# A change to a kernel

A Trainium2 kernel in raw Bass. Each change is traced through the code before it is run; then its result is given, and at the end why.

## The inputs

From the reference program:

~~~python
D_MODEL = 1024
BATCH = 1
SEQ = 256
DEPTH = 2
HEAD_DIM = 64
ROT_DIM = HEAD_DIM // 4
ROPE_THETA = 500000.0
NORM_EPS = 1e-6
Q_BLOCK = 128
D_FF = 2816
NEG_INF = -1e30
A_GROUPS = 4
A_CHUNK = 128
A_WIDTH = A_GROUPS * HEAD_DIM
B_HEADS = 12
B_KV_HEADS = 3
B_WIDTH = B_HEADS * HEAD_DIM
B_KV_WIDTH = B_KV_HEADS * HEAD_DIM
CMP_LEN = 32
CMP_STRIDE = 16
CMP_HIDDEN = 256
SLC_BLOCK = 64
SLC_TOPN = 8
WINDOW = 512
N_BRANCH = 3
FORCE_SCORE = 1e4
C_HEADS = 8
C_WIDTH = C_HEADS * HEAD_DIM
IDX_HEADS = 4
IDX_DIM = 32
IDX_ROT = IDX_DIM // 4
DSA_TOPK = 256
D_HEADS = 8
D_WIDTH = D_HEADS * HEAD_DIM
MOBA_BLOCK = 256
MOBA_TOPK = 3
EVEN_SPLITS = (2 * A_WIDTH, B_WIDTH) + (B_KV_WIDTH,) * 6 + (B_HEADS * N_BRANCH,)
ODD_SPLITS = (C_WIDTH, HEAD_DIM, HEAD_DIM, IDX_HEADS * IDX_DIM, IDX_DIM, IDX_HEADS, D_WIDTH, D_WIDTH, D_WIDTH)
EVEN_IN = sum(EVEN_SPLITS)
ODD_IN = sum(ODD_SPLITS)
MIX_OUT = A_WIDTH + B_WIDTH
N_EVEN = (DEPTH + 1) // 2
N_ODD = DEPTH // 2
DEPTH_2 = 1
def setup_inputs(seed=0):
    out = dict(first_inputs(seed))
    for name, value in second_inputs(seed + 1).items():
        if name != "x":
            out[name + "_2"] = value
    return out
def setup_inputs(seed=0):
    import zlib
    import numpy as np
    out = dict(_drawn_inputs(seed))
    spreads = {}
    factors = {'ev_cmp_pos_k': 4.312,
     'g_mix_2': 3.409,
     'w1_2': 3.445,
     'w2_2': 3.109,
     'a0_2': 3.999,
     'k_k_2': 62.1,
     'k_a_2': 2.902,
     'lnx_g_2': 58.16,
     'lnx_b_2': 40.218,
     'b_rgate_2': 34.49,
     'b_igate_2': 18.587,
     'g_ffn_2': 2.749,
     'b_rg_2': 6.04,
     'b_re_2': 27.786,
     'g_final_2': 28.014,
     'conv_b_2': 7.695,
     'b_ada_f_2': 3.105}
    for name, (base, spread) in spreads.items():
        noise = np.random.default_rng([zlib.crc32(name.encode()), seed]).standard_normal(out[name].shape)
        drawn = base * np.exp(spread * noise) if base else spread * noise
        out[name] = jnp.asarray(drawn.astype(out[name].dtype))
    for name, factor in factors.items():
        out[name] = (out[name] * factor).astype(out[name].dtype)
    return out
~~~

## The kernel

This version passes the check below. Parts that the changes do not touch are left out, as marked.

~~~python
from contextlib import ExitStack
import numpy as np
import concourse.bass as bass
from concourse import mybir
ALU = mybir.AluOpType
ACT = mybir.ActivationFunctionType
F32 = mybir.dt.float32
F32R = mybir.dt.float32r
I32 = mybir.dt.int32
U32 = mybir.dt.uint32
AX = mybir.AxisListType
P = 128
# ... lines 13 to 15 left out
RING = 4
SLOT = 2048
# ... lines 18 to 102 left out
    def wait_ge(self, sem, value):
        if self.seen.get(id(sem), 0) < value:
            self.seen[id(sem)] = value
            self.eng.wait_ge(sem, value)
    def up(self, sem):
        self.count[id(sem)] = self.count.get(id(sem), 0) + 1
        self.last = (sem, self.count[id(sem)])
        return sem, 1
    def own(self):
        if self.last is not None:
            self.wait_ge(*self.last)
# ... lines 114 to 119 left out
def split_tables(order):
    slots = [i for i, k in enumerate(order) if k[0] in SPLIT_TAGS]
    place, before, user, cyc = [], [], {}, 0
    for i in slots:
        cyc = (cyc + 1) % SRING
        if order[i][0] == "win2" and cyc < 2:
            cyc = 2
        if order[i][0] == "wout2":
            cyc = order[i][1]
# ... lines 129 to 132 left out
def build(nc, W, S, K, XI, POS, OUT):
    with ExitStack() as ctx:
        def sb(name, shape, dt=F32):
            return ctx.enter_context(nc.sbuf_tensor(name, shape, dt))
        def signals(names):
            return [ctx.enter_context(nc.semaphore(n)) for n in names.split()]
        order, rows = slot_order(), weight_rows()
        WE = W[rows.index(("moea", 0)):len(rows)].rearrange("(e x) p n -> e x p n", x=3)
        split_slots, split_place, split_before = split_tables(order)
        at = {order[i]: n for n, i in enumerate(split_slots)}
        ring = sb("ring", [P, RING, SLOT])
# ... lines 144 to 152 left out
        SQ = sb("SQ", [P, 8, T])
# ... lines 154 to 157 left out
        acc = sb("acc", [P, 2, 256])
        with ExitStack() as c2:
            AR = c2.enter_context(nc.sbuf_tensor("AR", [P, NAR], F32))
# ... lines 161 to 183 left out
        ps = ctx.enter_context(nc.psum_tensor("ps", [P, 8, 512], F32))
        d_pos, d_x, d_cons, d_cols, d_mats, d_out = signals("d_pos d_x d_cons d_cols d_mats d_out")
        d_ring = signals("d_ring0 d_ring1 d_ring2 d_ring3")
        (v_own,) = signals("v_own")
        a_wh, v_wl, p_raw = signals("a_wh v_wl p_raw")
        a_sq, p_ss, a_rms, v_xn, a_hh, v_hl, v_eps = signals("a_sq p_ss a_rms v_xn a_hh v_hl v_eps")
        v_sq, v_rs, v_gu = signals("v_sq v_rs v_gu")
        p_gu, a_silu, v_mul, a_ah, v_al, p_dn, p_res, v_x = signals("p_gu a_silu v_mul a_ah v_al p_dn p_res v_x")
        v_ada, p_ada, v_mod, a_tab, v_tab = signals("v_ada p_ada v_mod a_tab v_tab")
        p_pt, v_z, a_z, p_hT, a_hT, v_hT = signals("p_pt v_z a_z p_hT a_hT v_hT")
# ... lines 194 to 200 stand in the diff
        g_xb, p_w2, v_w2, a_w2, v_sh, v_cv = signals("g_xb p_w2 v_w2 a_w2 v_sh v_cv")
        p_gr, a_gr, v_mx, p_l1, a_l1, p_l2, a_l2 = signals("p_gr a_gr v_mx p_l1 a_l1 p_l2 a_l2")
        p_pp, p_tm, v_tm, a_tm, v_pb, p_gm, v_gm4, v_tt = signals("p_pp p_tm v_tm a_tm v_pb p_gm v_gm4 v_tt")
        p_n1, a_n1, p_n2, v_n2, a_av, a_wt, p_sa, v_sa, a_sa, v_un = signals("p_n1 a_n1 p_n2 v_n2 a_av a_wt p_sa v_sa a_sa v_un")
        a_gm, p_un, v_ya, v_mg, a_mh, v_ml = signals("a_gm p_un v_ya v_mg a_mh v_ml")
        v_yc, a_ys, v_yv, a_yr, v_yn, p_yt = signals("v_yc a_ys v_yv a_yr v_yn p_yt")
        v_wk, a_wk, p_wk = signals("v_wk a_wk p_wk")
        (v_ev,) = signals("v_ev")
        p_mr, v_mr, a_mr, g_mr = signals("p_mr v_mr a_mr g_mr")
        p_xt, a_xh, v_xl, p_xs, a_xs, v_xs, a_xw = signals("p_xt a_xh v_xl p_xs a_xs v_xs a_xw")
        p_th, v_oa, a_os, v_os = signals("p_th v_oa a_os v_os")
        d_md = signals("d_md0 d_md1")
# ... lines 213 to 220 left out
        ident = KC("ident")
# ... lines 222 to 232 left out
            def get(n):
                for sg_ in segs:
                    if sg_[1] - sg_[0] >= n:
                        sg_[0] += n
                        return AR[:, sg_[0] - n:sg_[0]]
                raise AssertionError((n, segs))
            return get
        raw_slots = [i for i, k in enumerate(order) if k[0] in ("cmpk", "cmpv", "pb", "pa")]
        def slot_read(n):
            if order[n][0] == "ada":
                return v_ada, order[n][1] + 1
            if order[n][0] in ("moea", "moeb"):
                return v_wl, len(split_slots) + n - order.index(("moea", 0)) + 1
            if n in split_slots:
                return v_wl, split_slots.index(n) + 1
            return p_raw, raw_slots.index(n) + 1
        def place_read(n):
            k = order[split_slots[n]]
            tag, u = k[0], k[1]
            if tag[:-1] in FFNS:
                f = FFNS.index(tag[:-1])
# ... lines 254 to 262 left out
            return p_pr, 4 * ("evout", "odout", "wout2").index(tag) + u + 1
        def ring_at(n):
            return d_ring[n % RING], 16 * (n // RING + 1)
# ... lines 266 to 269 left out
        def act_split(act, q, *ns):
            for n in ns:
                i = split_slots[n]
                for c in range(4):
                    if c == 0:
                        q.wait_ge(*ring_at(i))
                        if split_before[n] is not None:
                            q.wait_ge(*place_read(split_before[n]))
                    act.activation(hi(n)[:, c * 512:c * 512 + 512], ring[:, i % RING, c * 512:c * 512 + 512], ACT.Copy).then_inc(*q.up(a_wh))
        def dve_split(v, q, *ns):
            for n in ns:
                i = split_slots[n]
                for c in range(4):
                    s = slice(c * 512, c * 512 + 512)
                    q.wait_ge(a_wh, 4 * n + c + 1)
                    ins = v.tensor_tensor(lo(n)[:, s], ring[:, i % RING, s], hi(n)[:, s].bitcast(F32), ALU.subtract)
# ... lines 286 to 298 left out
        def act_norm(act, q, tag, x, between=(), nextf=ACT.Silu):
            n = NORM[tag]
            for i in range(4):
                q.wait_ge(*x(i))
                act.activation(SQ[:, 2 * i:2 * i + 2, :], XT[:, 2 * i:2 * i + 2, :], ACT.Square).then_inc(*q.up(a_sq))
# ... lines 304 to 310 left out
            act.activation(RS[:, :], ps[:, 7, 0:T], ACT.Sqrt, scale=1.0 / D, bias=epsc).then_inc(*q.up(a_rms))
            act.activation(warm2, KC("ones", 0, 1), nextf)
            if tag in SPLIT_NORM:
                for i in range(4):
                    q.wait_ge(v_xn, 4 * NORMED[tag] + i + 1)
                    act.activation(HH[:, 2 * i:2 * i + 2, :], SQ[:, 2 * i:2 * i + 2, :], ACT.Copy).then_inc(*q.up(a_hh))
        def dve_norm(v, q, tag, gain, shift=None, out=None, between=()):
# ... lines 318 to 322 left out
            v.reciprocal(RS[:, :], RS[:, :]).then_inc(*q.up(v_own))
            for i in range(5):
# ... lines 325 to 333 left out
                if i and tag in SPLIT_NORM:
                    j = 2 * i - 2
                    q.wait_ge(a_hh, 4 * SPLIT_NORM[tag] + i)
                    v.tensor_tensor(HL[:, j:j + 2, :], SQ[:, j:j + 2, :], HH[:, j:j + 2, :].bitcast(F32), ALU.subtract).then_inc(*q.up(v_hl))
# ... lines 338 to 350 left out
        def act_two_norms(act, q, x):
            for i in range(4):
                q.wait_ge(*x(i))
                act.activation(SQ[:, 2 * i:2 * i + 2, :], XT[:, 2 * i:2 * i + 2, :], ACT.Square).then_inc(*q.up(a_sq))
# ... lines 355 to 359 left out
            act.activation(RS[:, :], ps[:, 7, 0:T], ACT.Sqrt, scale=1.0 / D, bias=epsc).then_inc(*q.up(a_rms))
            q.wait_ge(v_sq, 20)
            act.activation(R2, R2, ACT.Sqrt, scale=1.0 / D, bias=epsc).then_inc(*q.up(a_rms))
            for i in range(4):
                q.wait_ge(v_xn, i + 1)
                act.activation(HH[:, 2 * i:2 * i + 2, :], SQ[:, 2 * i:2 * i + 2, :], ACT.Copy).then_inc(*q.up(a_hh))
        def dve_two_norms(v, q, gain, shift):
            v.tensor_tensor(g12, gain, C("nf"), ALU.mult).then_inc(*q.up(v_own))
            q.wait_ge(a_rms, 7)
            v.reciprocal(RS[:, :], RS[:, :]).then_inc(*q.up(v_own))
# ... lines 370 to 375 left out
            v.reciprocal(R2, R2).then_inc(*q.up(v_own))
# ... lines 377 to 379 left out
            for i in range(5):
                if i < 4:
                    for k in (2 * i, 2 * i + 1):
                        v.scalar_tensor_tensor(out=SQ[:, k, :], in0=XT[:, k, :], scalar=g12[:, k:k + 1], in1=R2, op0=ALU.mult, op1=ALU.mult).then_inc(*q.up(v_own))
# ... lines 384 to 386 left out
                if i:
                    j = 2 * i - 2
                    q.wait_ge(a_hh, 4 * SPLIT_NORM["mix2"] + i)
                    v.tensor_tensor(HL[:, j:j + 2, :], SQ[:, j:j + 2, :], HH[:, j:j + 2, :].bitcast(F32), ALU.subtract).then_inc(*q.up(v_hl))
# ... lines 391 to 404 left out
        def act_late_norm(act, q, tag, x, gain, before=(), between=(), columns=False):
# ... lines 406 to 413 left out
            for i in range(4):
                act.activation(SQ[:, 2 * i:2 * i + 2, :], XT[:, 2 * i:2 * i + 2, :], ACT.Square).then_inc(*q.up(a_sq))
# ... lines 416 to 419 left out
            if columns:
                act.activation(RC, ps[:, 7, 0:2], ACT.Sqrt, scale=1.0 / D, bias=epsc).then_inc(*q.up(a_rms))
            else:
                act.activation(RS[:, :], ps[:, 7, 0:T], ACT.Sqrt, scale=1.0 / D, bias=epsc).then_inc(*q.up(a_rms))
# ... lines 424 to 431 left out
        def dve_late_norm(v, q, tag, before=(), between=(), columns=False):
# ... lines 433 to 435 left out
            for w in (4, 2, 1):
                q.own()
                v.tensor_tensor(SQ[:, 0:w, :], SQ[:, 0:w, :], SQ[:, w:2 * w, :], ALU.add).then_inc(*q.up(v_sq))
# ... lines 439 to 441 left out
            v.reciprocal(r, r).then_inc(*q.up(v_rs))
# ... lines 443 to 548 left out
        def dve_ada(v, q, g):
            w = ring[:, order.index(("ada", g)) % RING, :].rearrange("p (k n) -> p k n", k=8)
            a = acc[:, g % 2, :]
            q.wait_ge(*ring_at(order.index(("ada", g))))
# ... lines 553 to 581 left out
        def dve_tables(v, q):
# ... lines 583 to 591 left out
            v.tensor_scalar(kk_, ang, float(1 / (2 * np.pi)), None, ALU.mult).then_inc(*q.up(v_own))
# ... lines 593 to 610 left out
            v.tensor_scalar(kk_, kk_, -1.0, float(np.pi / 2), ALU.mult, ALU.add).then_inc(*q.up(v_tab))
        def dve_softplus(v, q):
# ... lines 613 to 620 left out
            v.reciprocal(sp[:, 3], sp[:, 3]).then_inc(*q.up(v_own))
# ... lines 622 to 638 left out
        def act_softplus(act, q):
            q.wait_ge(v_tab, 2)
            act.activation(sp[:, 2], sp[:, 1], ACT.Exp, scale=-1.0).then_inc(*q.up(a_tab))
# ... lines 642 to 654 left out
        def pe_proj_tok(pe, q, tag, bank, side, tiles):
            t0, norm, ncol, banks = TILES[tag]
            for t in range(tiles):
# ... lines 658 to 660 left out
                else:
                    q.wait_ge((v_z, a_z)[t % 2], t0 // 2 + t // 2 - 1)
# ... lines 663 to 666 left out
        def act_proj_tile(act, q, tag, t, Z):
# ... lines 668 to 672 left out
            act.activation(Z[:, 1, 512 * g:512 * g + w], ps[:, banks[t], 0:w], ACT.Copy, scale=RC[:, 1:2]).then_inc(*q.up(a_z))
# ... lines 674 to 679 left out
        def dve_proj_tile(v, q, tag, t, Z):
# ... lines 681 to 685 left out
            v.tensor_scalar(Z[:, 0, 512 * g:512 * g + w], ps[:, banks[t], 0:w], RC[:, 0:1], None, ALU.mult).then_inc(*q.up(v_z))
# ... lines 687 to 692 left out
        def z_done(q, stage, n=5):
            q.wait_ge(v_z, 5 * stage + n)
            q.wait_ge(a_z, 5 * stage + n)
        def copied(q, g):
            q.wait_ge(*((v_hT, (g + 1) // 2) if g % 2 else (a_hT, g // 2 + 1)))
# ... lines 698 to 701 left out
        def pe_heads(pe, q, blocks, g0, banks, rows=128):
            for i in range(0, len(blocks), 4):
# ... lines 704 to 709 left out
                m.then_inc(*q.up(p_hT))
        def copy_heads(eng, q, dst, n, g0, banks, parity, rows=128):
            for i in range(0, n, 4):
# ... lines 713 to 715 left out
                q.wait_ge(p_hT, g + 1)
# ... lines 717 to 745 left out
        def act_masks(act, q):
            act.activation(mkI, ident, ACT.Copy).then_inc(*q.up(a_mk))
# ... lines 748 to 756 left out
        def pe_scores(pe, q, items, i, i0):
            br, th, heads, qT, kT, V, mask = items[i]
# ... lines 759 to 786 left out
        def pe_turn(pe, q, items, i, i0, s0):
# ... lines 788 to 790 left out
            blk = item_blocks(th)
# ... lines 792 to 816 left out
        def pe_outs(pe, q, items, i, i0, s0, PT):
            br, th, heads, qT, kT, V, mask = items[i]
            blk = item_blocks(th)
# ... lines 820 to 825 left out
            for r, h in enumerate(heads):
                for kb in range(th + 1):
                    w = blk.index((r, kb))
                    m = pe.matmul(ps[:, ob, r * 64:(r + 1) * 64], PT[:, i % 2, w * 128:(w + 1) * 128], V(h, kb), start=kb == 0, stop=kb == th)
            m.then_inc(*q.up(p_o))
        def dve_outs(v, q, items, i, i0, finish):
            q.wait_ge(a_e, i0 + i + 1)
            v.reciprocal(stats[:, i, 8:12], stats[:, i, 4:8]).then_inc(*q.up(v_own))
# ... lines 834 to 866 left out
        def pe_proj_out(pe, q, s, O, done):
            q.wait_ge(*done)
            for n in range(4):
                for w in range(4):
                    th, k = divmod(4 * n + w, 8)
                    m = pe.transpose(ps[:, n, w * 128:(w + 1) * 128], O[:, th, k * 128:(k + 1) * 128], ident)
# ... lines 873 to 899 left out
        def dve_proj_add(v, q, tag, g):
            s = ("evout", "odout", "wout2").index(tag)
# ... lines 902 to 909 left out
                v.tensor_tensor(xv, ps[:, 4 + g, :], xv, ALU.add).then_inc(*q.up(v_x))
        get = carve((4096, RB))
        eZ = get(2 * 2468).rearrange("p (a n) -> p a n", a=2)
# ... lines 913 to 918 stand in the diff
        eKT = get(1536).rearrange("p (n t) -> p n t", n=12)
        eTmp = AR[:, RB + 18432:RB + 19008]
# ... lines 921 to 932 stand in the diff
        ePT = get(2048).rearrange("p (a n) -> p a n", a=2)
        ctmp = eTmp[:, 0:512].rearrange("p (h d) -> p h d", h=8)
        otmp = get(256).rearrange("p (h d) -> p h d", h=4)
        vS = uv[:, :, 256:512]
        ssq = small[:, 100:102]
        sw = C("sgu_wT").rearrange("p (g t) -> p g t", g=4)
        gv = gts.rearrange("p a (h r) -> p a h r", r=3)
        Ob = eO[:, :, 256:1024].rearrange("p a (h d) -> p a h d", h=12)
        cst = small[:, 128:200].rearrange("p (k a h) -> p k a h", k=3, a=2)
        def causal_of(mixer):
            def causal(q, th):
                q.wait_ge(a_mk, 2 * mixer + 2)
                return mkC, 128 * th
            return causal
# ... lines 947 to 975 stand in the diff
                yield
            for a in range(2):
                q.wait_ge(v_sg, a + 1)
# ... lines 979 to 983 left out
            for a in range(2):
# ... lines 985 to 987 left out
                for g in range(3):
                    m = pe.transpose(ps[:, 7, g * 128:(g + 1) * 128], pc[:, a, 4 * g:4 * g + 4, :].rearrange("p h n -> p (h n)"), ident)
# ... lines 990 to 992 left out
                for gs in ((0, 1), (2,)):
                    if gs == (2,):
                        q.wait_ge(v_co, 2 * a + 1)
                    for g in gs:
                        m = pe.matmul(ps[:, 7, (g % 2) * 256:(g % 2) * 256 + 256], pct[:, a, g, :], VB[:, g].rearrange("p r d -> p (r d)"), start=True, stop=True)
# ... lines 998 to 1004 stand in the diff
                q.wait_ge(v_cm, a + 1)
                act.activation(pv, pv, ACT.Exp).then_inc(*q.up(a_ce))
                yield
            for a in range(2):
                q.wait_ge(p_ct, a + 1)
                act.activation(pct[:, a], ps[:, 7, 0:384].rearrange("p (g t) -> p g t", g=3), ACT.Copy).then_inc(*q.up(a_ct))
                yield
# ... lines 1012 to 1027 stand in the diff
            yield
            q.wait_ge(p_vb, 1)
            for r in range(4):
                ins = v.tensor_copy(VB[32 * r:32 * r + 32, :, r, :], ps[32 * r:32 * r + 32, 5, 0:192].rearrange("p (g d) -> p g d", g=3))
            ins.then_inc(*q.up(v_ev))
            yield
            for a in range(2):
                q.wait_ge(p_sg, a + 1)
                for g in range(4):
                    ins = v.scalar_tensor_tensor(out=eO[:, a, g * 64:(g + 1) * 64], in0=ps[:, (7, 5)[a], g * 64:(g + 1) * 64], scalar=C("sgu_b", g, g + 1),
                                                 in1=uv[:, a, g * 64:(g + 1) * 64], op0=ALU.add, op1=ALU.mult)
# ... lines 1039 to 1049 left out
            def behind(a):
                pv = pc[:, a, :, 0:15]
                q.wait_ge(a_ce, a + 1)
                v.tensor_reduce(cst[:, 1, a, :], pv, AX.X, ALU.add).then_inc(*q.up(v_own))
# ... lines 1054 to 1060 stand in the diff
            before(0)
            yield
            behind(0)
            before(1)
# ... lines 1065 to 1080 left out
        def pe_even_early(pe, q):
            for _ in range(4):
                yield
            z_done(q, 0, 2)
            pe_heads(pe, q, pairs(eZ, 0, 6)[0:8], 0, [4, 5])
            yield
            pe_heads(pe, q, pairs(eZ, 0, 6)[8:12], 2, [6])
            yield
            q.wait_ge(g_kv, 4)
            for i in range(4):
                if i:
                    copied(q, i - 1)
# ... lines 1093 to 1098 left out
            q.wait_ge(v_ev, 1)
            q.wait_ge(a_kt, 4)
            q.wait_ge(v_kt, 4)
            pe_heads(pe, q, pairs(eZ, 0, 6)[0:8], 3, [5, 6])
# ... lines 1103 to 1105 left out
            pe_heads(pe, q, pairs(eZ, 0, 6)[8:12], 5, [7])
            q.wait_ge(g_kv, 8)
            copied(q, 3)
            pe_heads(pe, q, twice_kv()[0:8], 6, [4, 5])
            yield
            copied(q, 4)
# ... lines 1112 to 1115 left out
        def pe_kt(pe, q, i):
            for a in range(2):
                m = pe.transpose(ps[:, KT_BANKS[i], a * 128:(a + 1) * 128], kv2[:, a, i // 3, i % 3].rearrange("p c d -> p (c d)"), ident)
            m.then_inc(*q.up(p_kt))
        def act_kct(act, q, i):
            q.wait_ge(p_kt, i + 1)
            q.wait_ge(v_ev, 1)
# ... lines 1123 to 1127 left out
        def act_even_early(act, q):
# ... lines 1129 to 1131 left out
            act_masks(act, q)
            for i in range(4):
                act_kct(act, q, i)
            yield
# ... lines 1136 to 1141 stand in the diff
            yield
            yield
            copy_heads(v, q, QN, 12, 0, [4, 5, 6], 1)
            q.wait_ge(p_hT, 3)
            z_done(q, 0, 3)
            dve_rope(v, q, eZ, 0, 18, 64, 8, eTmp, v_ev)
# ... lines 1148 to 1153 left out
            for w, pn in enumerate(("pos_k", "pos_v")):
                for h in range(3):
                    base = kct[3 * w + h]
                    lo8 = base.rearrange("p (n l c) -> p l n c", n=16, c=2)[:, 0:8, 0:15, 0]
                    hi8 = base.rearrange("p (n l c) -> p l n c", n=16, c=2)[:, 0:8, 1:16, 0]
                    pv = C(pn).unsqueeze(2)
                    q.wait_ge(a_kt, 3 * w + h + 1)
# ... lines 1161 to 1166 stand in the diff
            yield
        KT_BANKS = (7, 4, 5, 6, 7, 4)
        def pe_even(pe, q):
# ... lines 1170 to 1184 stand in the diff
                    for g in range(3, 9):
                        copied(q, g)
# ... lines 1187 to 1218 stand in the diff
                q.own()
                z = Ob[:, th, heads[0]:heads[0] + 4, :]
                if br == 0:
                    v.tensor_tensor(z, o, r.unsqueeze(2).broadcast_to([P, 4, 64]), ALU.mult).then_inc(*q.up(v_o))
# ... lines 1223 to 1225 left out
                    v.tensor_tensor(z, z, otmp, ALU.add).then_inc(*q.up(v_fin))
            steps = dve_even_side(v, q)
            def every_other():
                while True:
# ... lines 1230 to 1236 stand in the diff
            for a in range(2):
                for w in range(2):
                    src = eZ[:, a, 1152 + 192 * w:1152 + 192 * (w + 1)].rearrange("p (h d) -> p h d", h=3)
                    pool.tensor_copy(kv2[:, a, w], src.unsqueeze(2).broadcast_to([P, 3, 2, 64])).then_inc(*q.up(g_kv))
            q.wait_ge(p_kt, 6)
            q.wait_ge(v_ev, 1)
            for a in range(2):
                for w in range(2):
                    src = eZ[:, a, 768 + 192 * w:768 + 192 * (w + 1)].rearrange("p (h d) -> p h d", h=3)
                    pool.tensor_copy(kv2[:, a, w], src.unsqueeze(2).broadcast_to([P, 3, 2, 64])).then_inc(*q.up(g_kv))
            z_done(q, 0)
# ... lines 1248 to 1250 left out
        get = carve((4096, RB))
        oZ = get(2 * 2340).rearrange("p (a n) -> p a n", a=2)
        get = carve((RB, RB + 4096), (RB + 8192, RB + 14336))
        oQD, oKD, oQC = [get(8 * 128).rearrange("p (n t) -> p n t", n=8) for _ in range(3)]
        oKC = get(2 * 128).rearrange("p (n t) -> p n t", n=2)
        get = carve((0, 4096), (RB + 4096, RB + 8192), (RB + 14336, RB + 18432))
        oO = get(2 * 1024).rearrange("p (a n) -> p a n", a=2)
        oTmp = AR[:, 4096 + 4680:RB]
        IT = SQ[0:64, 0:3, :].rearrange("p k t -> p (k t)").rearrange("p (n t) -> p n t", n=6)
        wk = acc.rearrange("p a n -> p (a n)")[:, 0:384]
        rl = SQ[:, 3:7, :].rearrange("p k t -> p (k t)")
# ... lines 1262 to 1267 left out
        def chosen(q, th):
            q.wait_ge(a_mk, 4)
            q.wait_ge(v_ix, 3 + th)
            for g in range(15, 18):
                copied(q, g)
# ... lines 1273 to 1276 left out
        for br in (1, 0):
            for th in range(2):
                for g in range(2):
                    heads = [4 * g + r for r in range(4)]
                    if br == 0:
                        odd_items.append((0, th, heads, lambda h, th=th: oQC[half64(h), 4 * th + h // 2, :],
                                          lambda h, n: oKC[half64(h), 0:n, :], lambda h, kb: oZ[:, kb, 2276:2340], chosen))
                    else:
                        odd_items.append((1, th, heads, lambda h, th=th: oQD[half64(h), 4 * th + h // 2, :],
                                          lambda h, n: oKD[half64(h)].rearrange("p (a n) t -> p n a t", a=2)[:, h // 2, 0:n, :],
                                          lambda h, kb: oZ[:, kb, 1764 + 64 * h:1828 + 64 * h], causal_of(1)))
        ITEMS0, CHUNKS0, SECONDS0 = 12, 18, 6
        def pe_odd_early(pe, q):
            for _ in range(3):
# ... lines 1291 to 1294 left out
            copied(q, 9)
            copied(q, 10)
# ... lines 1297 to 1310 left out
        def pe_odd_side(pe, q):
            pe_proj_tile(pe, q, "odin", 9)
            yield
            q.wait_ge(v_z, 10)
# ... lines 1315 to 1318 left out
        def pe_odd(pe, q):
            q.wait_ge(v_z, 9)
            pe_proj_tile(pe, q, "odin", 8)
            def free(q, i):
                if i == -1:
                    z_done(q, 1, 4)
                    for g in range(11, 15):
                        copied(q, g)
                elif i == 0:
                    q.wait_ge(v_z, 10)
# ... lines 1329 to 1406 left out
        def dve_odd(v, q, chosen_rest):
            dve_proj_tile(v, q, "odin", 8, oZ)
            def finish(v, q, item, o, r):
                br, th, heads = item[0], item[1], item[2]
# ... lines 1411 to 1413 left out
        get = carve((4096, RB + 4096))
# ... lines 1415 to 1419 left out
        get = carve((0, 4096), (4096 + 36 * T + 12, NAR))
# ... lines 1421 to 1485 left out
        def act_win2(act, q):
            n0 = at[("win2", 0)]
            for g in range(18):
# ... lines 1489 to 1492 left out
                if g >= 8:
                    q.wait_ge(p_w2, g + 1)
                    if g >= 10:
                        q.wait_ge(v_sh, 3)
                        q.wait_ge(v_cv, 2)
                        act.activation(SG[:, c - 20:c - 18, :], pv, ACT.Sigmoid).then_inc(*q.up(a_w2))
                    else:
                        act.activation(GB[:, c - 16:c - 14, :], pv, ACT.Gelu_apprx_tanh).then_inc(*q.up(a_w2))
# ... lines 1501 to 1533 left out
        def pe_proj_p(pe, q, tag, y, b0, bank):
            for g in range(2):
                i = order.index((tag, g))
                w = ring[:, i % RING, :].rearrange("p (k n) -> p k n", k=4)
                q.wait_ge(*ring_at(i))
                for j in range(4):
# ... lines 1540 to 1544 left out
                    if j % 2:
                        m.then_inc(*q.up(p_raw if j == 3 else p_pp))
        def projected(q, tag, n):
            s = ("pb", "pa").index(tag)
            q.wait_ge(*((p_raw, 4 + 2 * s + n // 2 + 1) if n % 2 else (p_pp, 2 * s + n // 2 + 1)))
# ... lines 1550 to 1700 left out
        def act_second(act, q):
            for n, (bn, dst) in enumerate((("b_r", GR), ("b_i", GI))):
                q.wait_ge(p_gr, n + 1)
                for c in range(4):
                    act.activation(dst[:, c, :], half_bank(2 * n, c), ACT.Sigmoid, bias=C(bn, c, c + 1)).then_inc(*q.up(a_gr))
            for n, (w1, w2, r, dst, mix) in enumerate(LORAS):
# ... lines 1707 to 1709 left out
                act.activation(lr[0:r, :], ps[0:r, 4, 0:T], (ACT.Tanh, ACT.Copy, ACT.Sigmoid)[n]).then_inc(*q.up(a_l1))
                q.wait_ge(p_l2, n + 1)
                for c in range(4):
                    if n < 2:
                        act.activation(dst[:, c, :], half_bank(5, c), ACT.Sigmoid, bias=C(("w0", "a0")[n], c, c + 1)).then_inc(*q.up(a_l2))
# ... lines 1715 to 1720 left out
            act.activation(A_, A_, ACT.Sqrt).then_inc(*q.up(a_wk))
            act.activation(GR, GR, ACT.Sqrt).then_inc(*q.up(a_wk))
            q.wait_ge(v_wk, 5)
            act.activation(d4, d4, ACT.Sqrt).then_inc(*q.up(a_wk))
            q.wait_ge(v_wk, 7)
            act.activation(emid, mid[:, :, 1], ACT.Exp)
            act.activation(LW, LW, ACT.Exp).then_inc(*q.up(a_wk))
            act.activation(PP, CU, ACT.Exp).then_inc(*q.up(a_wk))
            q.own()
            act.activation(CU, CU, ACT.Exp, scale=-1.0).then_inc(*q.up(a_wk))
            q.wait_ge(p_raw, 6)
            act.activation(TN, ident.unsqueeze(1).broadcast_to([P, 16, 128]), ACT.Copy).then_inc(*q.up(a_wk))
            act.activation(TT2[1], ident.unsqueeze(1).broadcast_to([P, 8, 128]), ACT.Copy).then_inc(*q.up(a_wk))
# ... lines 1734 to 1752 left out
            for j in range(2):
# ... lines 1754 to 1756 left out
                act.activation(gst[:, 1, j, :], gst[:, 1, j, :], ACT.Sqrt).then_inc(*q.up(a_yr))
# ... lines 1758 to 1760 left out
        def dve_second(v, q):
# ... lines 1762 to 1769 left out
            v.tensor_tensor(DX[:, :, 1:T], SQ[:, :, 0:T - 1], SQ[:, :, 1:T], ALU.subtract).then_inc(*q.up(v_own))
            v.tensor_scalar(DX[:, :, 0:1], SQ[:, :, 0:1], -1.0, None, ALU.mult).then_inc(*q.up(v_own))
# ... lines 1772 to 1781 left out
            v.reciprocal(B_, B_).then_inc(*q.up(v_own))
# ... lines 1783 to 1818 left out
            v.reciprocal(d4, d4).then_inc(*q.up(v_own))
# ... lines 1820 to 1822 left out
            v.tensor_scalar(LW, LW, -float(np.exp(-0.5)), None, ALU.mult).then_inc(*q.up(v_own))
# ... lines 1824 to 1854 left out
            v.tensor_copy(TT2[0], ident.unsqueeze(1).broadcast_to([P, 8, 128])).then_inc(*q.up(v_tt))
# ... lines 1856 to 1906 left out
            def norm_var(j):
# ... lines 1908 to 1912 left out
                v.reciprocal(gst[:, 1, j, :], gst[:, 1, j, :]).then_inc(*q.up(v_own))
# ... lines 1914 to 1936 left out
        get = carve((8192, RB))
# ... lines 1938 to 1978 left out
        def pool_tables(pool, q):
            q.wait_ge(v_ml, 4)
            q.wait_ge(p_raw, 8)
# ... lines 1982 to 2041 left out
        def act_routing(act, q):
# ... lines 2043 to 2048 left out
            act.activation(eg, eg, ACT.Exp).then_inc(*q.up(a_mr))
            for k in range(8):
                if k == 4:
                    q.wait_ge(v_mr, 8)
                    act.activation(ELf, ELf, ACT.Exp).then_inc(*q.up(a_mr))
# ... lines 2054 to 2056 left out
        def dve_routing(v, q):
# ... lines 2058 to 2127 left out
            v.reciprocal(st8[:, 1, :], st8[:, 1, :]).then_inc(*q.up(v_own))
# ... lines 2129 to 2135 left out
            v.reciprocal(st8[:, 2, :], st8[:, 2, :]).then_inc(*q.up(v_own))
# ... lines 2137 to 2173 left out
        def place_free(q, n):
            if n >= 4:
                q.wait_ge(p_gu, U0 + 2 * ((n - 4) // 2) + (n - 4) % 2 + 1)
            elif n == 0:
                q.wait_ge(p_raw, 8)
# ... lines 2179 to 2182 left out
        def act_expert_split(act, q, n):
            i, h, l = split_expert(n)
            q.wait_ge(*ring_at(i))
            place_free(q, n)
            for c in range(2):
                s = slice(c * 1024, c * 1024 + 1024)
                act.activation(h[:, s], ring[:, i % RING, s], ACT.Copy).then_inc(*q.up(a_wh))
# ... lines 2190 to 2251 left out
        def act_experts(act, q):
            for u in range(PASSES + 2):
# ... lines 2254 to 2261 left out
                if 0 <= i < PASSES:
# ... lines 2263 to 2265 left out
                    act.activation(acc[:, i % 2, :], ps[:, 2, (i % 2) * 256:(i % 2) * 256 + 256], ACT.Copy).then_inc(*q.up(a_ah))
# ... lines 2267 to 2316 left out
        def sync_experts(sp_, q):
            row0 = rows.index(("moea", 0))
            n0 = order.index(("moea", 0))
            for u in range(PASSES):
# ... lines 2321 to 2323 left out
                for x in range(2):
                    n = n0 + 2 * u + x
                    q.wait_ge(*slot_read(n - RING))
                    src = W[row0 + 3 * u + x] if u < N_EXP else WE[bass.ds(e, 1), x]
                    sp_.dma_start(ring[:, n % RING, :], src).then_inc(d_ring[n % RING], 16)
# ... lines 2329 to 2484 left out
        def sync_program(sp_):
            q = Line(sp_)
            sp_.dma_start(XT[:, :, :], XI).then_inc(d_x, 16)
            for n in range(order.index(("moea", 0))):
                if n >= RING:
                    q.wait_ge(*slot_read(n - RING))
                sp_.dma_start(ring[:, n % RING, :], W[n]).then_inc(d_ring[n % RING], 16)
                if n == 3 * RING:
                    sp_.dma_start(cols[:, NC0:NCOL], S[:, NC0:NCOL]).then_inc(d_mats, 16)
            sync_experts(sp_, q)
            for n in range(4):
                q.wait_ge(v_xn, 4 * NORMED["final"] + n + 1)
                sp_.dma_start(OUT[:, 2 * n:2 * n + 2, :], SQ[:, 2 * n:2 * n + 2, :]).then_inc(d_out, 16)
# ... lines 2498 to 2504 left out
def pack_weights(i):
# ... lines 2506 to 2519 left out
    for l in range(2):
        units(f"f1_{l}", i["ffn1_w_gate"][l], i["ffn1_w_up"][l], i["ffn1_w_down"][l])
        units(f"f2_{l}", i["ffn2_w_gate"][l], i["ffn2_w_up"][l], i["ffn2_w_down"][l])
# ... lines 2523 to 2529 stand in the diff
    for s in sz:
        b.append(b[-1] + s)
    qc, kc, vc, qi, ki, wi, qd, kd, vd = [w[:, b[n]:b[n + 1]] for n in range(9)]
    od = np.concatenate([qi, ki, wi, qd, kd, kc, qc, vd, vc], 1)
    for tag, m in (("evin", ev), ("odin", od)):
        m = np.concatenate([m, np.zeros((1024, 2560 - m.shape[1]), m.dtype)], 1)
# ... lines 2536 to 2541 left out
    for tag, m in (("evout", i["ev_w_out"][0]), ("odout", i["od_w_out"][0]), ("win2", i["w_in_2"][0]), ("wout2", i["w_out_2"][0]),
                   ("ada", np.concatenate([i["w_ada_2"][0], i["w_ada_f_2"]], 1))):
# ... lines 2544 to 2548 left out
    for e in range(N_EXP):
        gu = np.stack([i["w1e_2"][0][e].reshape(8, P, 256), i["w3e_2"][0][e].reshape(8, P, 256)], 2).reshape(8, P, 512)
# ... lines 2551 to 2554 left out
    W = np.empty((len(rows), P, SLOT), np.float32)
# ... lines 2556 to 2558 left out
def pack_cols(i):
    a = np.zeros((P, NCOL), np.float32)
# ... lines 2561 to 2574 left out
    put("b_ada", col(np.concatenate([i["b_ada_2"][0], i["b_ada_f_2"]])))
    put("mu_rkv", col(i["mu_rkv_2"][0]))
    put("mu_wag", np.ascontiguousarray(i["mu_wag_2"][0].reshape(3, 8, P).transpose(2, 0, 1)).reshape(P, 24))
# ... lines 2578 to 2583 left out
    put("sgu_n", np.broadcast_to(i["ev_sgu_norm"][0][None, :], (P, 256)))
# ... lines 2585 to 2593 left out
    for n, k in (("wr", "w_rgate_2"), ("wi", "w_igate_2")):
        m = np.zeros((P, 4, P), np.float32)
# ... lines 2596 to 2599 left out
    m = np.concatenate([i["w_rg_2"][0], i["w_re_2"][0]], 1)
    put("wre", m.reshape(8, P, 36).transpose(1, 0, 2))
    put("bre", np.broadcast_to(np.concatenate([i["b_rg_2"][0], i["b_re_2"][0]])[None, :], (P, 36)))
    return a
def kernel(**inputs):
    import concourse.bacc as _bacc
    from concourse.bass_utils import run_bass_kernel_spmd as _run
    i = {k: np.asarray(v) for k, v in inputs.items()}
    nc = _bacc.Bacc("TRN2", target_bir_lowering=False, num_devices=1)
    arrays = {
        "in_w": pack_weights(i), "in_s": pack_cols(i), "in_k": const_array(),
        "in_x": np.ascontiguousarray(i["x"][0].T.reshape(8, P, T).transpose(1, 0, 2)),
        "in_p": np.ascontiguousarray(i["positions"][0].reshape(2, P).T),
# ... lines 2613 to 2619 left out
~~~

## The check

Each version is built for the chip and then run in the instruction-level simulator with its race detector on. The run must end, and the outputs must be finite and agree with the reference within bounds. A version can fail by a data race, a semaphore race, a deadlock, NaN or inf, wrong values, a read of memory that it has not written, or a refusal by the build. The simulator fills memory that was never written with NaN and refuses most reads of bytes that still belong to an earlier tile.

## Change 1, to the kernel above

~~~diff
--- before.py
+++ after.py
@@ -194,7 +194,7 @@
         a_mk, p_s, v_nm, a_e, p_t, a_pt, v_pt, p_o, v_o, v_fin = signals("a_mk p_s v_nm a_e p_t a_pt v_pt p_o v_o v_fin")
         p_ot, a_oh, v_ol, p_pr = signals("p_ot a_oh v_ol p_pr")
         g_kv, g_ms, p_kt, a_kt, v_kt, a_uv = signals("g_kv g_ms p_kt a_kt v_kt a_uv")
-        a_hid, p_hid, p_kc, p_vb = signals("a_hid p_hid p_kc p_vb")
+        a_hid, p_kc, p_vb = signals("a_hid p_kc p_vb")
         p_sg, v_sg, a_gate, p_cs, v_cm, a_ce, v_cp = signals("p_sg v_sg a_gate p_cs v_cm a_ce v_cp")
         p_ct, a_ct, p_co, v_co = signals("p_ct a_ct p_co v_co")
         v_rope2, p_ix, v_ix = signals("v_rope2 p_ix v_ix")
@@ -913,6 +913,7 @@
         kct = [AR[:, o:o + T] for o in [RB + 18432 + i * T for i in range(5)] + [RB + 9728]]
         get = carve((RB, RB + 4096))
         blk = get(2 * 16 * 45).rearrange("p (w l h n) -> p w l h n", w=2, l=16, h=3)
+        uv = get(2 * 512).rearrange("p (a n) -> p a n", a=2)
         QN = AR[:, RB + 8192:RB + 9728].rearrange("p (n t) -> p n t", n=12)
         get = carve((RB + 9984, RB + 14336), (RB + 18432, NAR - 640))
         eQT = get(1536).rearrange("p (n t) -> p n t", n=12)
@@ -921,12 +922,10 @@
         kv2 = SQ[:, 0:6, :].rearrange("p k t -> p (k t)").rearrange("p (a w h c d) -> p a w h c d", a=2, w=2, h=3, c=2)
         get = carve((0, 4096), (RB + 4096, RB + 8192), (RB + 14336, RB + 18432))
         eO = get(2 * 1024).rearrange("p (a n) -> p a n", a=2)
-        uv = get(2 * 512).rearrange("p (a n) -> p a n", a=2)
         hd = get(2 * 3 * 128).rearrange("p (c g r n) -> p c g r n", c=2, g=3, r=4)
         VB = get(3 * 256).rearrange("p (g r d) -> p g r d", g=3, r=4)
         pc = get(2 * 12 * 32).rearrange("p (a h n) -> p a h n", a=2, h=12)
         hid = get(2 * 2 * 45).rearrange("p (w c n) -> p w c n", w=2, c=2)
-        hidt = get(2 * 256).rearrange("p (w n) -> p w n", w=2)
         KCB = get(96)[:, 0:90].rearrange("p (g b n) -> p g b n", g=3, b=2)
         gts = get(72).rearrange("p (a n) -> p a n", a=2)
         pct = get(2 * 3 * 128).rearrange("p (a g t) -> p a g t", a=2, g=3)
@@ -947,29 +946,23 @@
         even_items = [(br, th, [4 * g + r for r in range(4)],
                        lambda h, th=th: eQT[64 * (h % 2):64 * (h % 2) + 64, 6 * th + h // 2, :],
                        lambda h, n, br=br: eKT[64 * (h % 2):64 * (h % 2) + 64, 6 * br + 2 * (h // 4):6 * br + 2 * (h // 4) + n, :],
-                       lambda h, kb, br=br: eZ[:, kb, 1536 + 192 * br + 64 * (h // 4):1536 + 192 * br + 64 * (h // 4) + 64], causal_of(0))
+                       lambda h, kb, br=br: eZ[:, kb, 2048 + 192 * br + 64 * (h // 4):2048 + 192 * br + 64 * (h // 4) + 64], causal_of(0))
                       for th in range(2) for br in range(2) for g in range(3)]
         def pe_even_side(pe, q):
-            for w in range(2):
-                q.wait_ge(a_hid, 2)
-                for c in range(2):
-                    m = pe.transpose(ps[:, (7, 5)[w], 45 * c:45 * c + 45], hidt[0:45, w, c * 128:(c + 1) * 128], ident[0:45, 0:45])
-                m.then_inc(*q.up(p_hid))
-            yield
-            q.wait_ge(v_ev, 6)
+            q.wait_ge(a_hid, 1)
             for r0 in (0, 64):
                 for c in range(2):
                     m = pe.matmul(ps[r0:r0 + 64, 7, 0:45], C("w2k", 64 * c, 64 * c + 64), hid[:, 0, c, :], start=c == 0, stop=c == 1)
             m.then_inc(*q.up(p_kc))
             yield
-            q.wait_ge(v_ev, 8)
+            q.wait_ge(v_ev, 6)
             for g in range(3):
                 for c in range(2):
                     m = pe.matmul(ps[:, 5, g * 64:(g + 1) * 64], hd[:, c, g].rearrange("p r n -> p (r n)"), C("w2v", 64 * c, 64 * c + 64), start=c == 0, stop=c == 1)
             m.then_inc(*q.up(p_vb))
             q.wait_ge(v_ev, 4)
             for a in range(2):
-                q.wait_ge(v_ev, (7, 9)[a])
+                q.wait_ge(v_ev, (5, 7)[a])
                 for g in range(4):
                     m = pe.matmul(ps[:, (7, 5)[a], g * 64:(g + 1) * 64], sw[:, g, :], vS[:, a, g * 64:(g + 1) * 64], start=True, stop=True)
                 m.then_inc(*q.up(p_sg))
@@ -998,7 +991,7 @@
                     m.then_inc(*q.up(p_co))
                     yield
         def act_even_side(act, q):
-            for _ in range(5):
+            for _ in range(4):
                 yield
             for a in range(2):
                 pv = pc[:, a, :, 0:15]
@@ -1012,16 +1005,12 @@
                 yield
                 yield
         def dve_even_side(v, q):
-            for w in range(2):
-                q.wait_ge(p_hid, w + 1)
-                v.tensor_copy(hid[:, w], ps[:, (7, 5)[w], 0:90].rearrange("p (c n) -> p c n", c=2)).then_inc(*q.up(v_ev))
-            yield
             q.wait_ge(p_kc, 1)
             q.wait_ge(g_ms, 3)
             for b in range(2):
                 ins = v.tensor_copy(KCB[64 * b:64 * b + 64, :, b, :], ps[64 * b:64 * b + 64, 7, 0:45].rearrange("p (g n) -> p g n", g=3))
             ins.then_inc(*q.up(v_ev))
-            q.wait_ge(v_ev, 6)
+            q.wait_ge(a_hid, 2)
             for c in range(2):
                 ins = v.tensor_copy(hd[:, c, :, :, 0:15], hid[:, 1, c, :].rearrange("p (g n) -> p g n", g=3).unsqueeze(2).broadcast_to([P, 3, 4, 15]))
             ins.then_inc(*q.up(v_ev))
@@ -1054,7 +1043,6 @@
                 q.own()
                 v.reciprocal(cst[:, 1, a, :], cst[:, 1, a, :]).then_inc(*q.up(v_own))
                 q.own()
-                q.wait_ge(a_gate, 1)
                 v.tensor_tensor(cst[:, 1, a, :], cst[:, 1, a, :], gv[:, a, :, 0], ALU.mult).then_inc(*q.up(v_own))
                 q.own()
                 v.tensor_tensor(pv, pv, KC("cm01", 15 * a, 15 * a + 15).unsqueeze(1).broadcast_to([P, 12, 15]), ALU.mult).then_inc(*q.up(v_cp))
@@ -1136,6 +1124,10 @@
             for i in range(4, 6):
                 act_kct(act, q, i)
             copy_heads(act, q, eQT, 12, 3, [5, 6, 7], 0)
+            q.wait_ge(v_z, 4)
+            act.activation(uv, eZ[:, :, 1536:2048], ACT.Gelu_apprx_tanh).then_inc(*q.up(a_uv))
+            q.wait_ge(v_ev, 3)
+            act.activation(ssq, ssq, ACT.Sqrt).then_inc(*q.up(a_uv))
             copy_heads(act, q, eKT[:, 0:4], 4, 6, [4], 0)
             yield
         def dve_even_early(v, q):
@@ -1161,6 +1153,12 @@
                     v.tensor_tensor(blk[:, w, 0:8, h, :], lo8, pv[:, 0:8].broadcast_to([P, 8, 15]), ALU.add)
                     ins = v.tensor_tensor(blk[:, w, 8:16, h, :], hi8, pv[:, 8:16].broadcast_to([P, 8, 15]), ALU.add)
             ins.then_inc(*q.up(v_ev))
+            q.wait_ge(a_uv, 1)
+            for a in range(2):
+                v.tensor_tensor_reduce(out=acc[:, a, :], in0=vS[:, a, :], in1=vS[:, a, :], scale=1.0, scalar=0.0,
+                                       op0=ALU.mult, op1=ALU.add, accum_out=ssq[:, a:a + 1]).then_inc(*q.up(v_own))
+            q.own()
+            v.tensor_scalar(ssq, ssq, 1.0 / 256, 1e-6, ALU.mult, ALU.add).then_inc(*q.up(v_ev))
             yield
             copy_heads(v, q, eQT[:, 8:12], 4, 5, [7], 1)
             copy_heads(v, q, eKT, 12, 6, [4, 5, 6], 1)
@@ -1170,15 +1168,15 @@
             q.wait_ge(d_mats, 16)
             q.wait_ge(v_ev, 2)
             for w, tag in enumerate(("cmpk", "cmpv")):
-                for lp in range(16):
-                    i = order.index((tag, lp // 8))
-                    if lp == 0:
-                        copied(q, 6 + w)
-                    q.wait_ge(*ring_at(i))
-                    m = pe.matmul(ps[0:45, 4 + w, 0:256], blk[:, w, lp].rearrange("p h n -> p (h n)"),
-                                  ring[:, i % RING, :].rearrange("p (l n) -> p l n", l=8)[:, lp % 8, :], start=lp == 0, stop=lp == 15)
-                    if lp % 8 == 7:
-                        m.then_inc(*q.up(p_raw))
+                copied(q, 6 + w)
+                for c in range(2):
+                    for lp in range(16):
+                        i = order.index((tag, lp // 8))
+                        q.wait_ge(*ring_at(i))
+                        m = pe.matmul(ps[:, 4 + w, 45 * c:45 * c + 45], ring[:, i % RING, :].rearrange("p (l n) -> p l n", l=8)[:, lp % 8, 128 * c:128 * c + 128],
+                                      blk[:, w, lp].rearrange("p h n -> p (h n)"), start=lp == 0, stop=lp == 15)
+                        if c and lp % 8 == 7:
+                            m.then_inc(*q.up(p_raw))
             def free(q, i):
                 if i == -1:
                     z_done(q, 0)
@@ -1187,32 +1185,25 @@
             pe_attention(pe, q, even_items, 0, 0, ePT, free, pe_even_side(pe, q))
         def act_even(act, q):
             copy_heads(act, q, eKT[:, 8:12], 4, 8, [6], 0)
-            z_done(q, 0)
-            act.activation(uv, eZ[:, :, 1956:2468], ACT.Gelu_apprx_tanh).then_inc(*q.up(a_uv))
-            q.wait_ge(v_ev, 3)
-            act.activation(ssq, ssq, ACT.Sqrt).then_inc(*q.up(a_uv))
-            act.activation(gts, eZ[:, :, 1920:1956], ACT.Sigmoid).then_inc(*q.up(a_gate))
             for w in range(2):
                 q.wait_ge(p_raw, 2 * w + 2)
-                act.activation(hidt[0:45, w, :], ps[0:45, 4 + w, 0:256], ACT.Gelu_apprx_tanh).then_inc(*q.up(a_hid))
+                act.activation(hid[:, w], ps[:, 4 + w, 0:90].rearrange("p (c n) -> p c n", c=2), ACT.Gelu_apprx_tanh).then_inc(*q.up(a_hid))
+            z_done(q, 0)
+            act.activation(gts, eZ[:, :, 2432:2468], ACT.Exp, scale=-1.0).then_inc(*q.up(a_gate))
             act_attention(act, q, even_items, 0, 0, ePT, act_even_side(act, q))
         def dve_even(v, q):
             z_done(q, 0)
             v.memset(hd, 0.0).then_inc(*q.up(v_own))
-            q.wait_ge(a_uv, 1)
-            q.wait_ge(p_hT, 9)
-            for a in range(2):
-                q.own()
-                v.tensor_tensor_reduce(out=SQ[:, a, :], in0=vS[:, a, :], in1=vS[:, a, :], scale=1.0, scalar=0.0,
-                                       op0=ALU.mult, op1=ALU.add, accum_out=ssq[:, a:a + 1]).then_inc(*q.up(v_own))
-            q.own()
-            v.tensor_scalar(ssq, ssq, 1.0 / 256, 1e-6, ALU.mult, ALU.add).then_inc(*q.up(v_ev))
             q.wait_ge(a_uv, 2)
             v.reciprocal(ssq, ssq).then_inc(*q.up(v_own))
             q.own()
             for a in range(2):
                 v.scalar_tensor_tensor(out=vS[:, a, :], in0=vS[:, a, :], scalar=ssq[:, a:a + 1], in1=C("sgu_n"), op0=ALU.mult, op1=ALU.mult).then_inc(*q.up(v_own))
             v.tensor_tensor(sw, sw, KC("triT").unsqueeze(1).broadcast_to([P, 4, 128]), ALU.mult).then_inc(*q.up(v_ev))
+            q.wait_ge(a_gate, 1)
+            v.tensor_scalar(gts, gts, 1.0, None, ALU.add).then_inc(*q.up(v_own))
+            q.own()
+            v.reciprocal(gts, gts).then_inc(*q.up(v_own))
             def finish(v, q, item, o, r):
                 br, th, heads = item[0], item[1], item[2]
                 v.tensor_tensor(r, r, gv[:, th, heads[0]:heads[0] + 4, 1 + br], ALU.mult).then_inc(*q.up(v_own))
@@ -1230,7 +1221,6 @@
                     next(steps, None)
                     yield
                     yield
-            q.wait_ge(a_gate, 1)
             dve_attention(v, q, even_items, 0, 0, ePT, finish, every_other())
         def pool_even(pool, q):
             z_done(q, 0, 3)
@@ -2523,7 +2513,7 @@
     w = i["ev_w_in"][0]
     b = [0, 512, 1280, 1472, 1664, 1856, 2048, 2240, 2432, 2468]
     a_, q, kc, vc, ksl, vsl, kw, vw, gl = [w[:, b[n]:b[n + 1]] for n in range(9)]
-    ev = np.concatenate([q, ksl, kw, kc, vc, vsl, vw, gl, a_], 1)
+    ev = np.concatenate([q, ksl, kw, kc, vc, a_, vsl, vw, gl], 1)
     w = i["od_w_in"][0]
     sz = [512, 64, 64, 128, 32, 4, 512, 512, 512]
     b = [0]
~~~

### Trace

1. Hunks in order.
 - The signals line drops `p_hid`.
 - `uv` (1024 words) moves from the late carve to `carve((RB, RB + 4096))` behind `blk`; `hidt` goes.
 - V columns in `even_items` move from 1536 to 2048.
 - `pe_even_side` loses the transposes into banks 7 and 5; its waits become `a_hid` 1, `v_ev` 6 and `(5, 7)`.
 - `act_even_side` has one idle yield fewer; `dve_even_side` loses two `hid` copies and a yield, and waits `a_hid` 2 before `hd`.
 - `behind` loses `a_gate` 1.
 - `act_even_early` gains the Gelu into `uv` and the Sqrt of `ssq`; `dve_even_early` gains the sum of squares, with scratch `acc`.
 - `pe_even` swaps the matmul operands, giving [128, 45] outputs in banks 4 and 5.
 - `act_even` writes `hid` directly, and the gate becomes Exp; `dve_even` adds 1 and takes the reciprocal; the `a_gate` wait moves.
 - `pack_weights` reorders `ev`.

2. Columns. The new `ev` is q 0:768, ksl 768:960, kw 960:1152, kc 1152:1344, vc 1344:1536, a_ 1536:2048, vsl 2048:2240, vw 2240:2432, gl 2432:2468. `even_items` reads 2048 + 192·br + 64·(h//4), so br=0, h=0 begins at 2048, and br=1, h=11 ends at 2432. Gelu reads 1536:2048 and the gate 2432:2468. All widths match, and kc/vc stay in place for `pool_even`.

3. `v_ev` count. `blk` ends at 2, as `q.wait_ge(v_ev, 2)` in `pe_even` requires. The sum of squares is 3, `sw` is 4, KCB is 5, `hd` is 6 and VB is 7. The PE waits 6 for `hd`; bank 7 for SGU a=0 waits 5 (KCB has read bank 7); bank 5 for a=1 waits 7 (VB has read bank 5). ACT's `v_ev` 3 is the sum of squares. The total falls from 9 to 7; no printed later wait names a number above 7, and hidden ones cannot be checked.

4. Compression matmul. lhsT is `ring[..., 128 * c:128 * c + 128]`, [128, 128]; rhs is `blk[:, w, lp]` flattened to [128, 45]. The output is `ps[:, 4 + w, 45 * c:45 * c + 45]`. For c=0, lp runs 0 to 15 with start at 0; then c=1 starts. The c=1 start clears the bank's written bits, but the c=0 group is already finished, and the Trainium skill's PSUM page says that only bits are cleared, not data. Columns 0:45 keep their sums. `p_raw` rises at c=1, lp=7 and lp=15, so each ring slot is released after its last reader, and `2 * w + 2` still names both. With c=0 needing both slots of a tag before either is released, does the four-slot ring block? The two slots of one tag must sit fewer than four apart in `order`; the list is not printed, and nothing printed separates them.

5. `hid`. ACT reads 90 columns, [128, 2, 45], and writes `hid[:, w]`; this equals what the two transposes used to yield. `hid[:, 0]` is read by the PE after `a_hid` 1; `hid[:, 1]` by DVE after `a_hid` 2. Does the PE write bank 5 while ACT still reads cmpv there? `p_vb` matmuls wait `v_ev` 6, and that DVE increment follows `a_hid` 2. That orders it. Bank 7 for `p_kc` was first written at the same place in the side program before, after the same `free` step.

6. Gate. Exp(-x), plus 1, then reciprocal is the sigmoid. `q.wait_ge(a_gate, 1)` now stands before the addition, `q.own()` before the reciprocal. `finish` and `behind` read `gv` later on DVE, after `q.own()` on larger `v_own` counts; `behind` has `q.own()` directly before its multiply. These cover the reciprocal's increment. The removed waits are redundant.

7. SGU norm. DVE waits `a_uv` 1, writes `acc[:, a, :]` and two separate `ssq` columns, then `q.own()` and the scale. ACT waits `v_ev` 3, DVE later waits `a_uv` 2 before the reciprocal, and `q.own()` precedes its use. Both inputs are `vS`, from the same start partition. `acc` is also used by `dve_ada`, whose PE readers and place in the program are left out; no printed line shows a reader open here.

8. Deadlock around the new pair. ACT's Gelu waits for `copy_heads(act, q, eQT, ...)` (group 4, `p_hT` 5) and `v_z` 4. The PE reaches group 4 after `v_ev` 1, `a_kt` 4 and `v_kt` 4. DVE's `v_ev` 1 precedes its `a_uv` wait. DVE's next head copy in the print is group 5, after the new block, and ACT's group 4 does not need it. ACT's `v_ev` 3 needs its own earlier Gelu and `a_kt` 6, issued before. `v_z` 4 is DVE's tile 3; the driver that interleaves tiles with the early generators is left out. No cycle is shown.

9. `eZ[:, :, 1536:2048]` is written as a=0 by DVE (`v_z`) and a=1 by ACT (`a_z`). The new wait is only `q.wait_ge(v_z, 4)`, where `z_done` waited for both. Is ACT's own half finished? The Trainium skill calls ScalarE's queue strict FIFO, but its VectorE page measures a stale ScalarE accumulator output read as the next op's scale, so issue order alone proves nothing. Another chain exists: ACT runs `act_kct` 0..3, the PE waits `a_kt` 4 before heads 3 and 4, and ACT waits `p_hT` 5 before the Gelu. If ACT's tile 3 is issued before those copies, this round trip through the PE separates the write from the read by several later ACT instructions. The placement is in hidden lines, so this closes only conditionally.

10. Space and lifetime of `uv`. `blk` occupies 1440 words and `uv` 1024, ending at RB+2464, inside RB+4096. It overlaps neither QN at RB+8192 nor the late carve, so `blk` survives until the cmp matmuls. The former contents are split weights; `blk` is already written there early, but `uv` reaches words 1440 to 2464, and the table of places is left out. Waiting on `v_z` 4 puts the Gelu behind DVE's copy of the fourth column group.

11. Side generators. PE, ACT and DVE each lose one turn (PE one yield, ACT 5 to 4, DVE one), so the relative schedule stays aligned. `hd`'s memset is followed by several `q.own()` calls before its copies.

12. Weighing. Layout, counts, shapes and PSUM reuse all agree. The riskiest new access is ACT's read of its own half of `eZ`, supported by the `a_kt` 4 to `p_hT` 5 chain; the next is `uv` over former weight places. Both would be data races, and neither is shown by printed lines. The forecast is a pass with some doubt.

Verdict before the run: it passes the check (chance of passing: 64 in 100).

### Result

The version failed with a data race.

~~~text
RaceCondition: Single-core race (core 0)
READ(AR) without proper synchronization with prior op WRITE(AR) which is Activation instruction #263, but this READ is only synchronized with Activation instructions through #262.
Prior Instruction I-12250 : ACT Activation wait:S[p_pt]>=8 out=[dt.float32@AR_set+8100:[[29984, 128], [1, 512]]] in=[dt.float32@ps_set+1536:[[4096, 128], [1, 512]], 0, dt.float32@small_set+493:[[512, 128], [1, 1]], 0] func=ActivationFunctionType.Copy  update:S[a_z]++1
Current Instruction I-12260 : ACT Activation wait:S[v_z]>=4 out=[dt.float32@AR_set+10944:[[29984, 128], [1, 1024]]] in=[dt.float32@AR_set+5632:[[29984, 128], [2468, 2], [1, 512]], 0, 1, 0] func=ActivationFunctionType.Gelu_apprx_tanh  update:S[a_uv]++1
~~~

## Trying a fix

Step 9 named this fault. I-12250 writes `AR` 8100 = 4096 + 2468 + 1536, the a=1 half of tile 3, and raises `a_z`; I-12260 waits only for `v_z` 4. Its chain reaches Activation #262, not #263. `z_done(q, 0, 4)` supplies the missing `a_z` 4.

~~~diff
--- before.py
+++ after.py
@@ -1125,5 +1125,5 @@
                 act_kct(act, q, i)
             copy_heads(act, q, eQT, 12, 3, [5, 6, 7], 0)
-            q.wait_ge(v_z, 4)
+            z_done(q, 0, 4)
             act.activation(uv, eZ[:, :, 1536:2048], ACT.Gelu_apprx_tanh).then_inc(*q.up(a_uv))
             q.wait_ge(v_ev, 3)
~~~

The fourth increment of `a_z` belongs to tile 3, so the wait orders the Gelu after both halves of its input. The write is already earlier on ACT, so waiting for it adds no cycle. No count or space changes. The remaining doubt is a fault the first one hid: `uv` over former weight places, or `acc` against its left-out PE readers. A pass is likelier than not. Chance of passing: 80 in 100.

The patched version passed the check.

The pass confirms that the added wait on `a_z` 4 closes the reported race and that no second fault stood behind it in this check: neither the forecast's doubt over `uv` nor the one over `acc` came true. The patch cures the fault with one wait and keeps every part of the change; `v_z` 4 stands as before. No other printed place needs mending. That the fourth increment of `a_z` is tile 3's write rests partly on left-out lines; the message's `AR` offset and `p_pt` 8, together with the pass, agree with it. The patched version was not run on a chip.

## Why change 1 failed

The rule comes from the message: an earlier Activation instruction on the same engine counts as finished only when a wait or an explicit drain covers it. Before the change the Gelu stood behind `z_done(q, 0)`, which waits on both semaphores and so covered the writes of ACT as well as those of DVE.

For a chip it is unclear. The Trainium skill's PSUM page calls ScalarE's queue strict FIFO; its VectorE page measures a ScalarE accumulator output read stale by the next op. Here other ACT work (`act_kct`, a head copy) likely stands between; that page says one intervening DVE op removed the stale read in its DVE case, and that measurement does not carry over to ScalarE by itself (not run).

The trace in hindsight. Step 9 reached the right access and asked the right question, then closed it conditionally with a chain: `a_kt` 4, the PE's heads, `p_hT` 5, the Gelu. That chain vouches only for ACT work issued no later than `act_kct` copy 3. The step's condition was that tile 3 was among it, and step 12 then leaned on the chain as support. The message shows that the condition did not hold.

The printed code left room for the opposite order. The run of `act_kct` 0 to 3 ends in a `yield`, a place where other ACT work can be issued before `act_kct` 4 and 5. Nothing printed after that point makes the Gelu wait on a count raised by or after ACT's own write of tile 3, since the latest ACT count that `p_hT` 5 is shown to need is `a_kt` 4. `z_done` itself names two semaphores for a two-engine buffer, and the change kept one.

Step 12 forecast a pass, though the Gelu had lost its wait on `a_z`, none stood in its place, and the condition of step 9 was still open.

To carry over. When a read of a buffer filled by two engines is moved and its joint wait becomes a wait on one semaphore, check the other writer too, even when it is the reading engine itself; a chain through another engine covers only what was issued before that chain began.
